# A change to a kernel

A Trainium2 kernel in raw Bass. Each change is traced through the code before it is run; then its result is given, and at the end why.

## The inputs

From the reference program:

~~~python
D_MODEL = 1024
BATCH = 1
SEQ = 512
DEPTH = 2
N_MIXERS = 2
N_LAYERS_A = (DEPTH + 1) // 2
N_LAYERS_B = DEPTH // 2
EPS = 1e-6
N_MOD = 6
MLA_HEADS = 16
Q_LORA = 512
KV_LORA = 256
QK_NOPE = 64
QK_ROPE = 32
V_HEAD = 64
ROPE_THETA = 10000.0
Q_BLOCK = 128
MASK_VALUE = -1e30
GDN_HEADS = 8
GDN_DK = 128
GDN_DV = 128
CONV_K = 4
CHUNK = 64
D_FF = 2816
N_EXPERTS = 8
TOP_K = 2
D_FF_EXPERT = 1408
MLA_IN = Q_LORA + KV_LORA + QK_ROPE
GDN_QKV = 2 * GDN_HEADS * GDN_DK + GDN_HEADS * GDN_DV
GDN_IN = GDN_QKV + GDN_HEADS * GDN_DV + 2 * GDN_HEADS
DEPTH_2 = 1
HEAD_DIM = 64
N_BRANCHES = 4
BRANCH_WIDTH = 256
RWKV_HEADS = 4
RWKV_WIDTH = RWKV_HEADS * HEAD_DIM
RWKV_DECAY_RANK = 64
RWKV_ICL_RANK = 64
RWKV_GATE_RANK = 128
RWKV_DECAY_SCALE = 0.606531
RWKV_LN_EPS = 64e-5
RWKV_COLS = 3 * RWKV_WIDTH + RWKV_DECAY_RANK + RWKV_ICL_RANK + RWKV_GATE_RANK
DIL_PATTERNS = ((128, 1), (512, 4), (2048, 16))
DIL_GROUPS = 3
DIL_HEADS_PER_GROUP = 4
DIL_QKV = DIL_HEADS * HEAD_DIM
def setup_inputs(seed=0):
    out = dict(first_inputs(seed))
    for name, value in second_inputs(seed + 1).items():
        if name != "x":
            out[name + "_2"] = value
    return out
def setup_inputs(seed=0):
    import zlib
    import numpy as np
    out = dict(_drawn_inputs(seed))
    spreads = {}
    factors = {'mla_q_norm': 6.69}
    for name, (base, spread) in spreads.items():
        noise = np.random.default_rng([zlib.crc32(name.encode()), seed]).standard_normal(out[name].shape)
        drawn = base * np.exp(spread * noise) if base else spread * noise
        out[name] = __import__('jax').numpy.asarray(drawn.astype(out[name].dtype))
    for name, factor in factors.items():
        out[name] = (out[name] * factor).astype(out[name].dtype)
    return out
~~~

## The kernel

This version passes the check below. Parts that the changes do not touch are left out, as marked.

~~~python
import math
from contextlib import ExitStack
import numpy as np
import concourse.bass as bass
from concourse import mybir
F32 = mybir.dt.float32
F32R = mybir.dt.float32r
I32 = mybir.dt.int32
ALU = mybir.AluOpType
ACT = mybir.ActivationFunctionType
AX = mybir.AxisListType.X
S = 512
P = 128
NEG = -1e30
FE = 1408
TILES = [-(-min(512, 1024 // (r + 1)) // 128) for r in range(8)]
BASE = [128 * sum(TILES[:r]) for r in range(8)]
ROWS = 128 * sum(TILES)
# ... lines 19 to 34 left out
    for _, k0, kc, m0, mw in pieces(K, M):
# ... lines 36 to 63 left out
    half = 16
# ... lines 65 to 186 left out
MUL, ADD, SUB, MAX, MIN = ALU.mult, ALU.add, ALU.subtract, ALU.max, ALU.min
GT, EQ = ALU.is_gt, ALU.is_equal
def stream():
# ... lines 190 to 193 left out
    def c(n):
        for _ in range(n):
            out.append(cond.pop(0))
# ... lines 197 to 211 left out
    turn = 0
# ... lines 213 to 245 left out
        self.h, self.name, self.core = nc.alloc_semaphore("s_" + name), name, core
        self.n, self.at, self.known, self.joined = 0, {}, known.get(name), 0
    def up(self, *events, by=1):
        self.n += by
        for e in events:
            self.at[(self.core.side, e) if self.core.side else e] = self.n
        return self.h, by
# ... lines 253 to 258 left out
        if not self.core.side and (1, event) in self.at:
# ... lines 260 to 268 left out
    def now(self):
        return self, self.n
class Seq:
    def __init__(self, eng):
        self.do, self.seen = eng, {}
    def wait_ge(self, *marks):
        for sem, value in marks:
            if value > self.seen.get(sem.name, 0):
                self.do.wait_ge(sem.h, value)
                self.seen[sem.name] = value
def tt(e, out, x, y, op):
    return e.do.tensor_tensor(out, x, y, op)
def ts(e, out, x, c0, c1, *ops):
    return e.do.tensor_scalar(out, x, c0, c1, *ops)
def stt(e, out, x, c, y, op0, op1):
    return e.do.scalar_tensor_tensor(out, x, c, y, op0, op1)
def act(e, out, x, f, **kw):
    return e.do.activation(out, x, f, **kw)
def free(use):
    return "free", use
# ... lines 289 to 291 left out
    def __init__(self, key, src, n, rs, gain, shift, dst, ring, src_ok, rs_ok, gain_ok=(), dst_ok=(), ring_ok=()):
        self.key, self.src, self.n, self.rs, self.gain, self.shift, self.dst, self.ring = key, src, n, rs, gain, shift, dst, ring
        self.src_ok, self.rs_ok, self.gain_ok, self.dst_ok, self.ring_ok = src_ok, rs_ok, gain_ok, dst_ok, ring_ok
class Core:
# ... lines 296 to 300 left out
        self.side = 0
        self.P, self.A, self.V, self.G = (self.sem(n) for n in ("matmuls", "scalar", "vector", "pool"))
        self.L = [self.sem(f"load{i}") for i in range(NST)]
# ... lines 304 to 307 left out
        self.place = {(n, i): k for k, (n, i, _) in enumerate(self.list)}
# ... lines 309 to 313 left out
        self.sent = 0
        self.expert = None
        self.use = {}
        self.prev = [None] * 8
        self.rot, self.turn = list(range(8)), 0
        self.memory()
    def sem(self, name):
        s = Sem(self.nc, name, self.known, self)
        self.sems.append(s)
        return s
    def at(self, name, shape, tile, dt=F32):
        return self.nc.alloc_sbuf_tensor_at(name, shape, dt, offset=BASE_SBUF + -(-int(tile * TILE) // 32) * 32)
    def memory(self):
        nc = self.nc
        self.ps = [nc.psum_tensor(f"ps{i}", [P, 512], F32).__enter__() for i in range(8)]
# ... lines 329 to 334 left out
        self.mod = [small[:, o + 48 * i:o + 48 * i + 48] for i in range(2)]
        self.col = small[:, o + 96:o + 160]
        self.cond = small[:, o + 160:o + 168]
        self.spare = small[:, o + 168:4096]
        self.heads = [(0, PRM[0][1]), (PRM[0][1], sum(w for _, w in PRM[0:3])), (n, n + sum(v.shape[1] for v in list(cst.values())[0:5]))]
        self.prm, o = {}, 0
# ... lines 341 to 354 left out
        self.sq = self.at("sq", [P, 512], 44)[:, :]
        part = self.at("part", [P, 2, 256], 45)
        self.part = [part[:, i, :] for i in range(2)]
    def c(self, n):
        return self.cst[n]
    def take(self, use, at=None):
        if at is None:
            at = self.rot[self.turn % len(self.rot)]
            self.turn += 1
        before, self.prev[at], self.use[self.side, use] = self.prev[at], use, at
        marks = [s(free(before)) for s in (self.A, self.V) if s.has(free(before))] if before else []
        assert marks or not before or self.A.known is None, (use, before)
        return self.ps[at], marks
    def bank(self, use):
        at = self.side, use
        return self.ps[self.use.get(at, self.known.get("use", {}).get(at, 0))]
    def banks(self, order):
        self.rot, self.turn = list(order), 0
    def size(self, i):
        name, n, _ = self.list[i]
        _, k0, kc, m0, mw = self.parts[name][n]
        return k0, kc, m0, mw
    def sync_load(self, upto):
        s = self.s
        while self.sent < min(upto, len(self.list)):
# ... lines 380 to 391 left out
            if name[:3] in ("gu1", "dn1"):
                src = self.d[name[:3]].rearrange("(e f) -> e f", e=8)[bass.DynSlice(self.expert[int(name[4:])], 1), off:off + P * w]
                src = src.rearrange("e (p n) -> (e p) n", p=P)
            else:
                src = self.d[name][off:off + P * w].rearrange("(p n) -> p n", p=P)
            s.do.dma_start(self.stage(i)[:, 0:w], src).then_inc(*self.load(i).up(i, by=16))
    def staging(self):
        self.slot, self.had, last, k, pool = [], [], {s: None for s in range(FIRST)}, FIRST, list(range(NST))
        self.opens, end = {}, None
        for i, (name, n, _) in enumerate(self.list):
# ... lines 402 to 419 left out
    def load(self, i):
        return (self.L + self.E + self.M)[self.slot[i]]
# ... lines 422 to 427 left out
        _, kc, _, mw = self.size(i)
# ... lines 429 to 432 left out
        _, kc, _, mw = self.size(i)
# ... lines 434 to 453 left out
        for j, half in list(self.due("a", name, n, more))[:halves]:
# ... lines 455 to 457 left out
        for j, half in list(self.due("v", name, n, more))[:halves]:
# ... lines 459 to 461 left out
        _, kc, _, mw = self.size(i)
# ... lines 463 to 465 left out
    def pe_gemm(self, key, name, ids, X, ok, at=(None, None), lead=1):
        p = self.p
        Xh, Xl = X
        KB = WSHAPE[name][0] // P
        got, ids = {}, list(ids)
        for first in [ids[0:lead]] + [[n] for n in ids[lead:]]:
            todo = []
            for n in first:
                i = self.place[name, n]
                k0, kc, m0, mw = self.size(i)
                if k0 == 0:
                    got.update({m0 + m: self.take((key, m0 + m), at[m]) for m in range(mw)})
                todo += [(n, i, m, kk) for m in range(mw) for kk in range(kc)]
            if first == ids[0:lead]:
                todo.sort(key=lambda o: (0, o[3]) if o[3] < 3 else (o[1], o[3]))
            for step, (n, i, m, kk) in enumerate(todo):
                k0, kc, m0, mw = self.size(i)
                hi, lo, wt = self.halved(i)
                q, (ps, vacant) = k0 + kk, got[m0 + m]
                wa, wb = hi[:, kk, m * P:(m + 1) * P], lo[:, kk, m * P:(m + 1) * P]
                if q == 0:
                    p.wait_ge(*vacant)
                p.wait_ge(wt(kk), *ok(q))
                self.mm(ps[:, :], wa, Xh[:, q, :], q == 0, False)
                self.mm(ps[:, :], wa, Xl[:, q, :], False, False)
                z = self.mm(ps[:, :], wb, Xh[:, q, :], False, q == KB - 1)
                if kk == kc - 1:
                    last = not any(o[0] == n for o in todo[step + 1:])
                    z.then_inc(*self.P.up(*([(key, m0 + m)] if q == KB - 1 else []), *([("w", i)] if last else [])))
                yield
# ... lines 496 to 512 left out
    def mm(self, out, lhsT, rhs, start=True, stop=True):
        return self.p.do.matmul(out, lhsT, rhs, start=start, stop=stop, skip_group_check=True)
# ... lines 515 to 517 left out
        v, V = self.v, self.V
# ... lines 519 to 531 left out
        use = ("mod", i, c)
        if (0, use) not in self.use:
# ... lines 534 to 539 left out
        ps = self.mod_bank(i, c)
# ... lines 541 to 548 left out
        ps = self.mod_bank(i, c)
# ... lines 550 to 555 left out
    def dve_mod(self, i, c, n=None):
        v, cols = self.v, slice(8 * c, 8 * c + 8)
        for o in range(4):
            v.wait_ge(self.P(("ada", i, 4 * c + o)))
        use = ("mod", i, c)
# ... lines 561 to 568 left out
    def gain(self, i, which):
        o = (i * 2 + (which > 0)) * 8
        return self.col[:, o:o + 8]
# ... lines 572 to 576 left out
        a, A = self.a, self.A
# ... lines 578 to 581 left out
        act(a, dst, dst, ACT.Exp, scale=-0.5, **kw).then_inc(*A.up(event))
    def pe_total(self, use, src, mark, ones=None, more=None):
        ps, vacant = self.take(use)
        ones = self.c("ones") if ones is None else ones
# ... lines 586 to 593 left out
    def dve_norm(self, N, after=None):
        v, V = self.v, self.V
# ... lines 596 to 613 left out
    def act_norm(self, N, after=None):
        a, A = self.a, self.A
# ... lines 616 to 640 left out
    def dve_add(self, key, m, src, g, mark, done=(), i=0, which=0):
        v, V = self.v, self.V
# ... lines 643 to 645 left out
        v, V = self.v, self.V
# ... lines 647 to 657 left out
class Mla:
    def mla(self):
        L = Space()
        L.X = tuple(self.at(n, [P, 8, 512], o, F32R) for n, o in (("xhi", 46), ("xlo", 54)))
        L.XK = tuple(t[:, 4:6, :] for t in L.X)
        L.V, L.O = self.at("mlav", [P, 4, 1024], 62), self.at("mlao", [P, 4, 1024], 70)
        L.raw = L.O[:, :, :].rearrange("p a b -> p (a b)").rearrange("p (m n) -> p m n", n=512)
        L.cs = self.at("rope", [P, 2, 512], 78)
        L.q = [self.at("mlaq", [96, 4, 512], 80)[:, i, :] for i in range(1)]
        q, k = self.at("mlaqh", [96, 4, 512], 80), self.at("mlakh", [96, 4, 512], 84)
        L.q, L.k = [q[:, i, :] for i in range(4)], [k[:, i, :] for i in range(4)]
        L.kr, L.tab = self.at("krope", [96, 512], 88)[:, :], self.at("tab", [P, 512], 89)[:, :]
        t, b, pt = self.at("tmp", [P, 4, 512], 90), self.at("prob", [P, 5, 512], 94), self.at("probt", [P, 4, 512], 99)
        L.tmp, L.sl, L.pt = [t[:, i, :] for i in range(4)], [b[:, i, :] for i in range(5)], [pt[:, i, :] for i in range(4)]
        L.rs, L.rq = L.sl[0], L.pt[0]
        L.XE = tuple(self.at(n, [P, 2, 512], o, F32R) for n, o in (("xkhi", 95), ("xklo", 97)))
        L.cols = [self.spare[:, 8 * i:8 * i + 8] for i in range(6)]
        L.scale = 96.0 ** -0.5
        L.raw_ok = lambda m: self.V(("win", "raw", m))
        L.n1 = Norm("n1", lambda m: self.x[:, m, :], 8, L.rs, self.gain(0, 0), self.mod[0][:, 0:8], L.X, L.tmp,
                    lambda m: [self.Dx("x")], [self.A("rs1")], [self.V(("n1", "gain"))],
                    (), [self.P(("sqx", 7))])
        L.nq = Norm("nq", lambda m: L.raw[:, m, :], 4, L.rq, self.prm["qn"], None, L.X, L.tmp,
                    lambda m: [L.raw_ok(m)], [self.A("rsq")], (), [self.P(("win", 6))], [self.V("krope"), self.P("sumq")])
        L.nk = Norm("nk", lambda m: L.raw[:, 4 + m, :], 2, L.rs, self.prm["kvn"], None, L.XE, [L.raw[:, 6, :], L.raw[:, 7, :]],
                    lambda m: [L.raw_ok(4 + m)], [self.A("rsk")])
# ... lines 684 to 694 left out
    def mla_pe(self, L):
        p, P_, A, V = self.p, self.P, self.A, self.V
        p.wait_ge(self.Dh[2]("constants head"))
        ps, vacant = self.take("sqx")
# ... lines 699 to 705 left out
        for step, _ in enumerate(self.pe_gemm("win", "win", (2, 0, 1, 3), L.X, self.normed("n1"))):
# ... lines 707 to 711 left out
        for _ in self.mla_project(L, 0):
# ... lines 713 to 722 left out
        def turn(n):
            w = (units[n][1] + 1) * P
            ps, vacant = self.take(("t", n))
            p.wait_ge(*vacant, A(("e", n)))
            for c in range(0, w, P):
                z = self.tr(ps[:, c:c + P], L.sl[n % 5][:, c:c + P])
            z.then_inc(*P_.up(("t", n)))
# ... lines 730 to 759 left out
        for _ in self.pe_gemm("wo", "wo", range(4), L.X, lambda q: [V(("ot", "l", q))]):
            pass
    def mla_act(self, L):
        a, A, P_, V = self.a, self.A, self.P, self.V
# ... lines 764 to 867 left out
        self.last_square = L.tmp[1], A(("wo", "q", 7))
    def rope_angles(self, L):
        v, V, A = self.v, self.V, self.A
# ... lines 871 to 1005 left out
class Ffn:
# ... lines 1007 to 1113 left out
    def ffn0_act(self, L):
# ... lines 1115 to 1120 left out
        def between(e, j):
# ... lines 1122 to 1124 left out
            elif 0 < n <= len(blank):
                a0 = blank[n - 1]
# ... lines 1127 to 1186 left out
    def ffn2_dve(self, L):
# ... lines 1188 to 1195 left out
        for m in range(8):
            y = L.acc[:, m, :]
            stt(v, y, y, self.prm["fpost"][:, m:m + 1], self.bank("f2sum")[:, :], MUL, MUL).then_inc(*V.up(("f2", "n", m)))
# ... lines 1199 to 1206 left out
class Gdn:
    LEVELS = (2, 4, 8, 16, 32, 64)
    def gdn(self):
# ... lines 1210 to 1239 left out
        self.banks(range(7))
        L.rounds = self.gdn_rounds()
        self.gdn_pe(L)
        self.gdn_act(L)
        self.gdn_dve(L)
# ... lines 1245 to 1251 stand in the diff
        self.gdn_out_pool(L)
        self.fence = [s.now() for s in (self.P, self.A, self.V, self.G)]
        self.x_ok = [self.V(("go", "x", 7))]
    def gdn_in_pe(self, L):
        p, P_, A = self.p, self.P, self.A
        self.pe_total("xs3", self.sq, self.V(("f0", "t", 6)), more=self.last_square)
        for _ in self.pe_gemm("gin", "gin", range(16), L.X, self.normed("n3"), lead=2):
            pass
# ... lines 1260 to 1269 left out
        self.mm(ps[:, 32:64], self.c("ones"), L.sm(1)).then_inc(*P_.up("gsum"))
    def gdn_in_act(self, L):
# ... lines 1272 to 1276 left out
        for n in range(16):
            self.act_ahead("gin", max(n, 1))
            for m in (2 * n, 2 * n + 1):
# ... lines 1280 to 1288 left out
                act(a, L.pad[m % 3][:, 4:516], self.bank(use)[:, :], ACT.Copy).then_inc(*A.up(free(use), ("padded", m)))
# ... lines 1290 to 1294 left out
        act(a, L.tmp[0][0:16, :], self.bank(("gba", 0))[0:16, :], ACT.Copy).then_inc(*A.up(free(("gba", 0)), "ba"))
        a.wait_ge(V("softplus"))
        act(a, L.sm(2), L.sm(2), ACT.Exp).then_inc(*A.up())
        a.wait_ge(A.now())
        act(a, L.sm(2), L.sm(2), ACT.Ln, bias=1.0).then_inc(*A.up("softplus"))
        act(a, L.sm(10)[:, 0:8], self.prm["alog"], ACT.Exp).then_inc(*A.up("alog"))
        act(a, L.s3(0), L.ba[:, :, 0:8], ACT.Exp, scale=-1.0).then_inc(*A.up("beta"))
        a.wait_ge(V("ksc"))
        act(a, L.sm(4), L.sm(4), ACT.Exp).then_inc(*A.up("ksc"))
        act(a, L.small[:, 5:7, :], L.small[:, 2:4, :], ACT.Exp).then_inc(*A.up("dec"))
# ... lines 1305 to 1369 left out
    def gdn_pe(self, L):
        p, P_, A, V, G = self.p, self.P, self.A, self.V, self.G
        done = self.gdn_ada(L)
        last = len(L.rounds) - 1
        tri, ident, ones = self.c("tri"), self.c("ident"), self.c("ones")
        p.wait_ge(*self.fence)
        for r, live in enumerate(L.rounds):
            for h, st in live:
# ... lines 1378 to 1380 left out
                S = [slice(c * P, (c + 1) * P) for c in range(4)]
# ... lines 1382 to 1446 left out
                elif st >= 17:
                    c, half = (0, 1) if st == 17 else ((st - 16) // 2, (st - 16) % 2)
# ... lines 1449 to 1475 left out
    def gdn_act(self, L):
# ... lines 1477 to 1481 left out
        for live in L.rounds:
            for h, st in live:
# ... lines 1484 to 1512 left out
                elif st >= 17:
                    c, half = (0, 1) if st == 17 else ((st - 16) // 2, (st - 16) % 2)
# ... lines 1515 to 1521 left out
    def gdn_dve(self, L):
# ... lines 1523 to 1530 left out
        for r, live in enumerate(L.rounds):
            for h, st in live:
# ... lines 1533 to 1535 left out
                idx = lambda c: slice(c * 8 + h, c * 8 + h + 1)
# ... lines 1537 to 1559 left out
                elif st >= 17:
                    c, half = (0, 1) if st == 17 else ((st - 16) // 2, (st - 16) % 2)
# ... lines 1562 to 1621 left out
    def gdn_out_pe(self, L):
        p, P_, V = self.p, self.P, self.V
        p.wait_ge(*self.fence)
        for h in range(8):
            ps, vacant = self.take(("go", "t", h))
            p.wait_ge((self.G if h % 3 == 2 else V)(("go", "o", h)), *vacant)
            for c in range(4):
# ... lines 1629 to 1636 stand in the diff
        act(a, L.sm(8), L.sm(8), ACT.Ln, bias=self.c("e6"), scale=1.0 / 128).then_inc(*A.up())
        a.wait_ge(A.now())
        act(a, L.sm(8), L.sm(8), ACT.Exp, scale=-0.5).then_inc(*A.up("go_rs"))
        for h in range(8):
            self.act_high("gy", L.X, h, L.tmp[h % 6], V(("gy", "r", h)))
        for n in range(4):
            self.act_ahead("go", n, n < 3)
# ... lines 1644 to 1646 left out
    def gdn_out_dve(self, L):
# ... lines 1648 to 1650 left out
        rsd = lambda h: L.sm(8)[:, h * 4:h * 4 + 4].unsqueeze(2).broadcast_to([P, 4, P])
        self.dve_gain("n4", 1, 3, "nf1")
        v.wait_ge(A("go_rs"))
        for h in range(8):
            O4 = c3(L.qkv[:, 16 + h, :])
            if h % 3 != 2:
                tt(v, O4, O4, rsd(h), MUL).then_inc(*V.up(("go", "o", h)))
            r, use = L.tmp[h % 6], ("go", "t", h)
# ... lines 1659 to 1666 stand in the diff
                    self.dve_sum("go", m - 1, L.tmp[0:2])
    def gdn_out_pool(self, L):
        g, G, A = self.g, self.G, self.A
        c3 = lambda ap: ap.rearrange("p (c i) -> p c i", c=4)
        g.wait_ge(*self.fence, A("go_rs"))
        for h in (2, 5):
            O4 = c3(L.qkv[:, 16 + h, :])
            rsd = L.sm(8)[:, h * 4:h * 4 + 4].unsqueeze(2).broadcast_to([P, 4, P])
            tt(g, O4, O4, rsd, MUL).then_inc(*G.up(("go", "o", h)))
class Moe:
    def moe(self):
        L = Space()
        L.X = tuple(self.at(n, [P, 8, 512], o, F32R) for n, o in (("mxhi", 46), ("mxlo", 54)))
        rows, t = self.at("mrows", [P, 4, 1024], 62), self.at("mtmp", [P, 8, 512], 70)
        L.rows, L.tmp = [rows[:, i, :] for i in range(4)], [t[:, i, :] for i in range(8)]
        L.H = tuple(self.at(n, [P, 11, 512], o, F32R) for n, o in (("mhhi", 78), ("mhlo", 89)))
        sm = self.at("msmall", [P, 516], 100)
        L.sm = sm[:, 0:384].rearrange("p (a n) -> p a n", a=12)
        L.s64, L.s8, L.came = sm[:, 384:448], sm[:, 448:496].rearrange("p (a n) -> p a n", a=6), sm[:, 496:516]
        L.f = lambda i: L.sm[:, i, :]
# ... lines 1687 to 1700 stand in the diff
        self.banks(range(4))
        self.route_pe(L)
        self.route_act(L)
        self.route_dve(L)
        self.route_pool(L)
        self.route_sync(L)
        self.banks(range(8))
# ... lines 1708 to 1712 left out
        self.combine_pe(L)
        self.combine_act(L)
        self.fence = [s.now() for s in (self.P, self.A, self.V, self.G)]
        self.x_ok = [self.V(("mo", "x", 7))]
# ... lines 1717 to 1766 stand in the diff
        v, V, P_, A = self.v, self.V, self.P, self.A
        f, s3, s8, s64 = L.f, L.s3, L.s8, L.s64
        m1, m2, m3 = L.m1, L.m2, L.m3
        v.wait_ge(*self.fence)
        v.do.tensor_copy(L.tok, self.c("tok")).then_inc(*V.up("tok"))
        gain = self.gain(1, 3)
# ... lines 1773 to 1806 stand in the diff
        run, key, rk = s8[:, 0, :], s8[:, 1, :], s8[:, 2, :]
        then(ts(v, run, tot(0), 1.0, None, MUL))
        for c in range(1, 4):
            then(tt(v, s64[:, 8 * c:8 * c + 8], s64[:, 8 * c:8 * c + 8], run, ADD))
            then(tt(v, run, run, tot(c), ADD))
        then(stt(v, key, run, 8.0, self.c("rank"), MUL, ADD))
# ... lines 1813 to 1816 left out
        then(v.do.tensor_reduce(rk, w64, AX, ADD))
        then(tt(v, w64, outer(rk), inner(self.c("io8")), EQ))
        then(tt(v, w64, w64, inner(self.c("base")), MUL))
        then(v.do.tensor_reduce(s8[:, 4, :], w64, AX, ADD))
        then(ts(v, s8[:, 4, :], s8[:, 4, :], 1.0, None, SUB))
        places = s64[:, 0:32].rearrange("p (c e) -> p c e", c=4)
        then(tt(v, places, places, s8[:, 4, :].unsqueeze(1).broadcast_to([P, 4, 8]), ADD))
# ... lines 1824 to 1860 stand in the diff
        for e in engines:
            e.wait_ge(self.V("flag"))
        flag = nc.values_load(L.flag[0:1, 0:1], min_val=0, max_val=1)
        before = [s.n for s in counts], self.sent, {k: set(x) for k, x in self.made.items()}, list(self.prev), self.turn
        loads = [s.n for s in self.L + self.M]
        seen = [dict(e.seen) for e in engines]
        self.side = 1
# ... lines 1868 to 1877 left out
        with nc.Else():
            self.experts_side(L, FEW)
            for e, s, value in zip(engines, counts, after):
                while s.n < value:
                    e.do.sem_inc(*s.up(by=min(value - s.n, 128)))
# ... lines 1883 to 1906 left out
        for e in (self.p, self.a, self.v, self.g):
            e.wait_ge(*all_done)
    def experts_pe(self, L, tiles):
        p, P_, A, V = self.p, self.P, self.A, self.V
# ... lines 1911 to 1917 stand in the diff
                    for m in range(q, q + 4):
                        k = self.tr(ps[:, (m - q) * P:(m - q + 1) * P], L.rows[i % 3][:, m * P:(m + 1) * P])
                    k.then_inc(*P_.up(("x", r, t, q)))
        def turn(r, j):
            n = tiles[r]
            ps, vacant = self.take(("h", r, j))
            p.wait_ge(*vacant)
            for t in range(n):
                if t % 2 == 0:
                    p.wait_ge(V(("z", r, j, t // 2)))
                k = self.tr(ps[:, t * P:(t + 1) * P], L.gate[L.z[r, j, t // 2] % 2][:, 256 + (t % 2) * P:384 + (t % 2) * P])
            k.then_inc(*P_.up(("h", r, j)))
# ... lines 1930 to 1968 left out
    def experts_act(self, L, tiles):
        a, A, P_, V = self.a, self.A, self.P, self.V
        def gather(r):
            for t in range(tiles[r]):
                for q in (0, 4):
                    use = ("x", r, t, q)
                    a.wait_ge(P_(use))
                    if r and q == 0 and t == 0:
                        a.wait_ge(P_(("w", self.place[f"gu1_{r - 1}", 10])))
                    act(a, L.X[0][:, q:q + 4, t * P:(t + 1) * P], self.bank(use)[:, :].rearrange("p (m n) -> p m n", m=4), ACT.Copy).then_inc(*A.up(("xh", r, t, q)))
        def turn(r, j):
            use = ("h", r, j)
            a.wait_ge(P_(use))
            if r and j == 0:
                a.wait_ge(P_(("w", self.place[f"dn1_{r - 1}", 7])))
            act(a, L.H[0][:, j, 0:tiles[r] * P], self.bank(use)[:, 0:tiles[r] * P], ACT.Copy).then_inc(*A.up(("hh", r, j)))
        gather(0)
        for r in range(8):
            n = tiles[r]
            for j in range(11):
                self.act_ahead(f"gu1_{r}", j)
                for i in range((n + 1) // 2):
# ... lines 1991 to 1994 left out
                    src = self.bank(use)[:, 0:256 * w].rearrange("p (t f) -> p t f", t=w)
                    act(a, L.gate[k % 2][:, 0:w * P].rearrange("p (t f) -> p t f", t=w), src[:, :, 0:P], ACT.Silu).then_inc(*A.up(("s", r, j, i)))
# ... lines 1997 to 2001 left out
            for m0 in range(4):
                for i in range(2):
                    self.act_ahead(f"dn1_{r}", 2 * m0 + i)
                for t in range(n):
# ... lines 2006 to 2010 left out
                    act(a, dst[:, 256 * (m0 % 2):256 * (m0 % 2) + 256], self.bank(use)[:, 0:256], ACT.Copy).then_inc(*A.up(free(use)))
                    if m0 % 2:
                        a0 = BASE[r] + t * P
                        a.wait_ge(A.now())
                        a.do.dma_start(self.d["yrows"][a0:a0 + P, 256 * (m0 - 1):256 * (m0 + 1)], dst).then_inc(*y.up(("y", r, m0 // 2, t), by=16))
    def experts_dve(self, L, tiles):
        v, V, P_, A = self.v, self.V, self.P, self.A
        def gather(r):
            for t in range(tiles[r]):
                for q in (0, 4):
# ... lines 2021 to 2023 left out
                    tt(v, l, self.bank(use)[:, :].rearrange("p (m n) -> p m n", m=4), h.bitcast(F32), SUB).then_inc(*V.up(("xl", r, t, q), free(use)))
        def turn(r, j):
            use, w = ("h", r, j), tiles[r] * P
            v.wait_ge(A(("hh", r, j)))
            tt(v, L.H[1][:, j, 0:w], self.bank(use)[:, 0:w], L.H[0][:, j, 0:w].bitcast(F32), SUB).then_inc(*V.up(("hl", r, j), free(use)))
        gather(0)
        for r in range(8):
            n = tiles[r]
            for j in range(11):
                self.dve_ahead(f"gu1_{r}", j)
                for i in range((n + 1) // 2):
                    w, k, use = min(2, n - 2 * i), L.z[r, j, i], ("gu", r, j, i)
                    src = self.bank(use)[:, 0:256 * w].rearrange("p (t f) -> p t f", t=w)
                    s, z = (L.gate[k % 2][:, c:c + w * P].rearrange("p (t f) -> p t f", t=w) for c in (0, 256))
                    v.wait_ge(A(("s", r, j, i)))
                    tt(v, z, s, src[:, :, P:256], MUL).then_inc(*V.up(("z", r, j, i), free(use)))
                if j:
                    turn(r, j - 1)
            if r < 7:
                gather(r + 1)
            turn(r, 10)
            for i in range(8):
# ... lines 2046 to 2066 stand in the diff
        g.wait_ge(self.P.now(), self.A.now(), self.V.now())
        for c in range(4):
            for n in range(2):
                at = bass.IndirectOffsetOnAxis(L.idx[:, 4 * n + c:4 * n + c + 1], 0)
                g.do.indirect_dma_start(L.sp[:, 2 * c + n, :], None, self.d["yrows"], at).then_inc(*self.Dg[2 * c + n].up("pair", by=16))
    def combine_dve(self, L):
        v, V = self.v, self.V
        v.wait_ge(V("shares"))
        for c in range(4):
            g1, g2 = L.sp[:, 2 * c, :], L.sp[:, 2 * c + 1, :]
            v.wait_ge(self.Dg[2 * c]("pair"))
            ts(v, g1, g1, L.e1[:, c:c + 1], None, MUL).then_inc(*V.up())
            v.wait_ge(self.Dg[2 * c + 1]("pair"), V.now())
            stt(v, g1, g2, L.e2[:, c:c + 1], g1, MUL, ADD).then_inc(*V.up(("sum", c)))
# ... lines 2081 to 2100 left out
    def pe_squares(self, use, ring):
        ps, vacant = self.take(use)
        self.p.wait_ge(*vacant)
        for m in range(8):
            self.p.wait_ge(self.A((use, "q", m)))
            self.mm(ps[:, :], self.c("ones"), ring[m % len(ring)], m == 0, m == 7).then_inc(*self.P.up((use, m), *([use] if m == 7 else [])))
# ... lines 2107 to 2121 left out
class Branches:
# ... lines 2123 to 2213 left out
    def units_pe(self, U, between=None):
# ... lines 2215 to 2221 left out
        def turn(n):
            W = U.width(n)
            p.wait_ge(A((U.key, "e", n)))
            for o in range(0, W, 512):
                w = min(512, W - o)
                ps, vacant = self.take((U.key, "t", n, o))
                p.wait_ge(*vacant)
                for c in range(0, w, P):
                    z = self.tr(ps[:, c:c + P], U.sl[n % len(U.sl)][:, o + c:o + c + P])
                z.then_inc(*P_.up((U.key, "t", n, o)))
# ... lines 2232 to 2354 left out
    def dilated_act(self, L, D):
        a, A, P_ = self.a, self.A, self.P
        a.wait_ge(*self.fence)
        def load(h):
            for g, tb in enumerate(D.tab[h % 2]):
                a.do.dma_start(tb, self.d["tab"][1 + 4 * g + h][:, 512 - tb.shape[1]:512]).then_inc(*self.Dd[h % 2][g].up(("tab", h, g), by=16))
# ... lines 2361 to 2643 left out
    def merge_act(self, L, M):
        a, A, V, G = self.a, self.A, self.V, self.G
        a.wait_ge(*self.fence)
        def load(m):
            i = (m - 1) % 4
            a.do.dma_start(M.g[i], L.gz[4 * m:4 * m + 4].rearrange("n p f -> p n f")).then_inc(*self.Dr[i].up(("gz", m), by=16))
# ... lines 2650 to 2712 left out
class Rwkv:
# ... lines 2714 to 2803 left out
    def rwkv_in_act(self, L, R):
# ... lines 2805 to 2824 left out
        for m in range(2):
# ... lines 2826 to 2840 left out
            for n in range(4):
                use = ("tm", m, n)
                a.wait_ge(P_(use))
                act(a, R.tm[:, n, :, m * P:(m + 1) * P], self.bank(use)[:, :].rearrange("p (i f) -> p i f", i=4), ACT.Copy,
                    scale=-1.0 if n == 1 else 1.0).then_inc(*A.up(free(use)))
# ... lines 2846 to 2900 left out
    def rwkv_solve_pe(self, L, R):
        p, P_, A, V, G = self.p, self.P, self.A, self.V, self.G
        S = [slice(i * P, (i + 1) * P) for i in range(4)]
# ... lines 2904 to 3199 left out
def program(nc, ins, items=None, stop=99):
    d = {n: nc.dram_tensor("in_" + n, v.shape, mybir.dt.from_np(v.dtype), kind="ExternalInput").ap() for n, v in ins.items()}
    d["hrows"] = nc.dram_tensor("hrows", (S, 1024), F32).ap()
# ... lines 3203 to 3218 left out
~~~

## The check

Each version is built for the chip and then run in the instruction-level simulator with its race detector on. The run must end, and the outputs must be finite and agree with the reference within bounds. A version can fail by a data race, a semaphore race, a deadlock, NaN or inf, wrong values, a read of memory that it has not written, or a refusal by the build. The simulator fills memory that was never written with NaN and refuses most reads of bytes that still belong to an earlier tile. The race detector takes semaphore waits and drains, with what follows from them, as order. Queue order serves between TensorE's matmuls and transposes, except in the row-tile case below; on another engine it does not order a compute instruction's write after an earlier compute instruction's read, whatever the distance. It also counts as data races, when nothing orders them, two engines on one PSUM bank and 32-partition quadrant, reads included; two matmuls from different row tiles of one tiling mode into one bank and quadrant; and two Pool instructions in which different Q7 cores both read or both write the same 16 partitions, the cores being counted from each operand's start partition. A wait on an engine's compute instruction covers its earlier compute instructions. Most reads of SBUF or PSUM bytes last written under another tensor's name are refused, padding included.

## Change 1, to the kernel above

~~~diff
--- before.py
+++ after.py
@@ -1245,7 +1245,9 @@
         self.gdn_pool(L)
         self.fence = [s.now() for s in (self.P, self.A, self.V, self.G)]
         L.X = tuple(self.at(n, [P, 8, 512], o, F32R) for n, o in (("gyhi", 46), ("gylo", 54)))
-        self.banks(range(8))
+        self.wrg, self.shifted, self.wrs = self.spare[:, 0:64], self.spare[:, 64:128], self.spare[:, 128:136]
+        self.count = self.at("count", [P, P], 101.25)[:, :]
+        self.banks(range(4))
         self.gdn_out_pe(L)
         self.gdn_out_act(L)
         self.gdn_out_dve(L)
@@ -1629,8 +1631,23 @@
                 s = slice(c * P, (c + 1) * P)
                 z = self.tr(ps[:, s], L.qkv[:, 16 + h, s])
             z.then_inc(*P_.up(("go", "t", h)))
-        for _ in self.pe_gemm("go", "go", range(4), L.X, lambda q: [V(("gy", "l", q))]):
-            pass
+        self.lb = [self.take(("lb", c), at=4 + c) for c in range(4)]
+        for k, _ in enumerate(self.pe_gemm("go", "go", range(4), L.X, lambda q: [V(("gy", "l", q))])):
+            if k == 32:
+                ps, vacant = self.take("count")
+                p.wait_ge(V("wrs"), *vacant)
+                self.mm(ps[:, 0:8], self.c("ones"), self.wrs)
+                self.mm(ps[:, P:2 * P], self.c("ones"), self.c("tri")).then_inc(*P_.up("count"))
+            elif k >= 48:
+                self.pe_scores((k - 48) // 4, k % 4)
+    def pe_scores(self, m, c):
+        p, (ps, vacant) = self.p, self.lb[c]
+        if m == 0:
+            p.wait_ge(*vacant)
+        p.wait_ge(self.V(("go", "x", m)))
+        z = self.mm(ps[:, 0:8], self.x[:, m, c * P:(c + 1) * P], self.wrg[:, 8 * m:8 * m + 8], m == 0, m == 7)
+        if m == 7:
+            z.then_inc(*self.P.up(("lb", c)))
     def gdn_out_act(self, L):
         a, A, V = self.a, self.A, self.V
         a.wait_ge(*self.fence)
@@ -1659,8 +1676,21 @@
             v.wait_ge(P_(use), *([V(("gy", "l", h - 6))] if h >= 6 else []))
             stt(v, r, self.bank(use)[:, :], self.prm["on"], L.sz[:, h, :], MUL, MUL).then_inc(*V.up(("gy", "r", h), free(use)))
             self.dve_low("gy", L.X, h, r, V.now())
+        by_block = lambda ap: ap.rearrange("p (m e) -> p m e", m=8)
+        col = lambda ap: ap.unsqueeze(2).broadcast_to([P, 8, 8])
         for n in range(4):
             self.dve_ahead("go", n, n < 3)
+            if n == 0:
+                v.wait_ge(V(("n4", "gain")), V(("mod", 1, 3)))
+                tt(v, by_block(self.wrg), by_block(self.prm["wr"]), col(self.gain(1, 3)), MUL).then_inc(*V.up("wrg"))
+                tt(v, by_block(self.shifted), by_block(self.prm["wr"]), col(self.mod[1][:, 24:32]), MUL).then_inc(*V.up())
+                v.wait_ge(V.now())
+                v.do.tensor_reduce(self.wrs, self.shifted.rearrange("p (m e) -> p e m", m=8), AX, ADD).then_inc(*V.up("wrs"))
+            elif n == 3:
+                b = self.bank("count")
+                v.wait_ge(P_("count"))
+                v.do.tensor_copy(self.shifted[:, 0:8], b[:, 0:8]).then_inc(*V.up("bias"))
+                v.do.tensor_copy(self.count, b[:, P:2 * P]).then_inc(*V.up("counted", free("count")))
             for m in (2 * n, 2 * n + 1):
                 self.dve_add("go", m, self.bank(("go", m))[:, :], self.mod[1][:, 16:24], P_(("go", m)), [free(("go", m))], 1, 2)
                 if m:
@@ -1687,14 +1717,17 @@
         L.s3 = lambda i: L.sm[:, i, :].rearrange("p (c e) -> p c e", c=4)
         L.m1, L.m2, L.m3 = L.sm[:, 8, 0:4], L.sm[:, 8, 4:8], L.sm[:, 8, 8:12]
         L.e1, L.e2 = L.sm[:, 9, 0:4], L.sm[:, 9, 4:8]
-        L.idx, L.ids, L.tok, L.ent, L.flag = (self.at(n, [P, w], 101.05 + o / 32, I32)[:, :] for n, w, o in (
-            ("idx", 8, 0), ("ids", 8, 1), ("tok", 4, 2), ("ent", 16, 3), ("flag", 1, 5)))
+        L.idx, L.ids, L.tok, L.ent, L.came0, L.flag = (self.at(n, [P, w], 101.05 + o / 32, I32)[:, :] for n, w, o in (
+            ("idx", 8, 0), ("ids", 8, 1), ("tok", 4, 2), ("ent", 16, 3), ("came0", 4, 4), ("flag", 1, 5)))
         L.rs, spare = self.at("mrs", [P, 512], 101.5)[:, :], self.at("mspare", [P, 512], 102.5)[:, :]
         L.gate = [L.tmp[6], L.tmp[7]]
         L.out = [self.sq, self.at("mout", [P, 512], 45)[:, :], L.rs, spare]
-        self.Dh = [self.sem(f"hrows{c}") for c in range(4)]
+        L.pick = [self.at(f"pick{n}", [P, 4, P], 78 + n)[:, :, :] for n in range(4)]
+        L.rows4, L.total, L.rst = rows, self.spare[:, 72:76], self.spare[:, 76:80]
+        self.Dh = [self.sem(f"hrows{c}") for c in range(2)]
+        self.Dahead = [self.sem(f"ahead{t}") for t in range(3)]
         self.Dsc = [self.sem(f"scatter{i}") for i in range(8)]
-        self.Dcame = [self.sem(f"came{i}") for i in range(2)]
+        self.Dcame = self.sem("came")
         self.Drow = {side: [self.sem(f"row{side}_{i}") for i in range(3)] for side in (1, 2)}
         self.Dy = {side: [self.sem(f"y{side}_{i}") for i in range(4)] for side in (1, 2)}
         self.Dg = [self.sem(f"gather{i}") for i in range(8)]
@@ -1717,50 +1750,65 @@
     def route_pe(self, L):
         p, P_, A, V = self.p, self.P, self.A, self.V
         p.wait_ge(*self.fence)
+        last, last_ok = self.last_square
+        blocks = [slice(c * P, (c + 1) * P) for c in range(4)]
+        for m in (4, 5):
+            for c in range(4):
+                self.pe_scores(m, c)
         self.pe_total("xs4", self.sq, V(("go", "t", 6)), more=self.last_square)
-        lb = [self.take(("lb", c), at=4 + c) for c in range(4)]
-        for m in range(8):
+        ps, vacant = self.take("total")
+        p.wait_ge(*vacant)
+        for c, s in enumerate(blocks):
+            self.mm(ps[:, c:c + 1], self.sq[:, s], self.c("ones")[:, 0:1], True, False)
+            z = self.mm(ps[:, c:c + 1], last[:, s], self.c("ones")[:, 0:1], False, True)
+        z.then_inc(*P_.up("total"))
+        for m in (6, 7):
+            for c in range(4):
+                self.pe_scores(m, c)
+        def turn(m):
             ps, vacant = self.take(("hr", m))
             p.wait_ge(A(("rn", m)), *vacant)
-            for c in range(4):
-                s = slice(c * P, (c + 1) * P)
-                if m == 0:
-                    p.wait_ge(*lb[c][1])
-                self.mm(lb[c][0][:, 0:8], L.tmp[m][:, s], self.prm["wr"][:, 8 * m:8 * m + 8], m == 0, m == 7)
+            for s in blocks:
                 z = self.tr(ps[:, s], L.tmp[m][:, s])
-            z.then_inc(*P_.up(("hr", m), *([("lb", c) for c in range(4)] if m == 7 else [])))
+            z.then_inc(*P_.up(("hr", m)))
+        for m in range(6):
+            turn(m)
         ps, vacant = self.take("ranks")
         p.wait_ge(V("taken"), *vacant)
         self.mm(ps[:, 0:32], self.c("tri"), L.f(6))
         self.mm(ps[:, 32:64], self.c("ones"), L.f(6)).then_inc(*P_.up("ranks"))
+        for m in (6, 7):
+            turn(m)
+        ps, vacant = self.take("came")
+        p.wait_ge(*vacant)
+        for n in range(4):
+            p.wait_ge(V(("pick", n)))
+            for c in range(4):
+                z = self.mm(ps[:, n:n + 1], L.pick[n][:, c, :], self.c("tok")[:, c:c + 1], c == 0, c == 3)
+            z.then_inc(*P_.up(("came", n)))
     def route_act(self, L):
-        a, A, P_, V, G = self.a, self.A, self.P, self.V, self.G
+        a, A, P_, V = self.a, self.A, self.P, self.V
         a.wait_ge(*self.fence)
         self.pin("natural_log_exp_and_others")
         self.act_rstd("xs4", 1024, "e6", L.rs, "rs4")
+        a.wait_ge(P_("total"))
+        act(a, L.rst, self.bank("total")[:, 0:4], ACT.Ln, bias=self.c("e6"), scale=1.0 / 1024).then_inc(*A.up(free("total")))
+        a.wait_ge(A.now())
+        act(a, L.rst, L.rst, ACT.Exp, scale=-0.5).then_inc(*A.up("rst"))
         def norm(m):
             r = L.tmp[m]
             a.wait_ge(V(("rn", m)))
             act(a, r, r, ACT.Identity, bias=self.mod[1][:, 24 + m:25 + m]).then_inc(*A.up(("rn", m)))
-        for m in range(3):
-            norm(m)
+        norm(0)
+        norm(1)
         for m in range(8):
-            if m + 3 < 8:
-                norm(m + 3)
+            if m + 2 < 8:
+                norm(m + 2)
             a.wait_ge(P_(("hr", m)))
-            for c in range(2):
-                act(a, L.rows[c][:, m * P:(m + 1) * P], self.bank(("hr", m))[:, c * P:(c + 1) * P], ACT.Copy).then_inc(
-                    *A.up(*([("hrow", m), free(("hr", m))] if c else [])))
-        for c in range(4):
-            a.wait_ge((A if c < 2 else V)(("hrow", 7)))
-            a.do.dma_start(self.d["hrows"][c * P:(c + 1) * P, :], L.rows[c]).then_inc(*self.Dh[c].up("hrows", by=16))
+            src = self.bank(("hr", m))[:, :].rearrange("p (c n) -> p c n", c=4)
+            act(a, L.rows4[:, :, m * P:(m + 1) * P], src, ACT.Copy).then_inc(*A.up(("hrow", m), free(("hr", m))))
         a.wait_ge(V("gap"))
         act(a, L.e2, L.m3, ACT.Exp).then_inc(*A.up("e2"))
-        for i in range(8):
-            a.wait_ge(self.Dsc[i]("sent"))
-        table = self.d["place"].rearrange("(p t) c -> p (t c)", p=P)
-        for i, (a0, a1) in enumerate(((0, TILES[0]), (TILES[0], ROWS // P))):
-            a.do.dma_start(L.came[:, a0:a1], table[:, a0:a1]).then_inc(*self.Dcame[i].up("came", by=16))
         self.pin("silu_and_others")
         a.wait_ge(*self.blank)
     def route_dve(self, L):
@@ -1773,34 +1821,31 @@
         v.wait_ge(A("rs4"), V(("n4", "gain")))
         def norm(m):
             stt(v, L.tmp[m], self.x[:, m, :], gain[:, m:m + 1], L.rs, MUL, MUL).then_inc(*V.up(("rn", m)))
-        for m in range(3):
-            norm(m)
-        for m in range(8):
-            if m + 3 < 8:
-                norm(m + 3)
-            v.wait_ge(A(("hrow", m)))
-            for c in range(2, 4):
-                v.do.tensor_copy(L.rows[c][:, m * P:(m + 1) * P], self.bank(("hr", m))[:, c * P:(c + 1) * P]).then_inc(
-                    *V.up(*([("hrow", m), free(("hr", m))] if c == 3 else [])))
+        norm(0)
+        norm(1)
         def then(z, *events):
             z.then_inc(*V.up(*events))
             v.wait_ge(V.now())
         wide = lambda ap: ap.unsqueeze(2).broadcast_to([P, 4, 8])
         rank = self.c("rank").unsqueeze(1).broadcast_to([P, 4, 8])
-        v.wait_ge(P_(("lb", 3)))
+        v.wait_ge(P_(("lb", 3)), A("rst"), V("bias"))
         for c in range(4):
-            then(v.do.tensor_copy(f(0)[:, 8 * c:8 * c + 8], self.bank(("lb", c))[:, 0:8]), free(("lb", c)))
-        def first(src, mx, cand, pick):
+            then(stt(v, f(0)[:, 8 * c:8 * c + 8], self.bank(("lb", c))[:, 0:8], L.rst[:, c:c + 1], self.shifted[:, 0:8], MUL, ADD), free(("lb", c)))
+        def first(src, mx, cand, pick, ms):
             then(v.do.tensor_reduce(mx, s3(src), AX, MAX))
             then(tt(v, s3(cand), s3(src), wide(mx), EQ))
+            norm(ms[0])
             then(tt(v, s3(cand), s3(cand), rank, MUL))
             then(v.do.tensor_reduce(m3, s3(cand), AX, MAX))
+            norm(ms[1])
             then(tt(v, s3(pick), s3(cand), wide(m3), EQ))
             then(stt(v, s3(pick), s3(cand), 0.0, s3(pick), GT, MUL))
-        first(0, m1, 1, 2)
+        first(0, m1, 1, 2, (2, 3))
         then(stt(v, f(3), f(2), -3e38, f(0), MUL, ADD))
-        first(3, m2, 4, 5)
+        first(3, m2, 4, 5, (4, 5))
         then(tt(v, f(6), f(2), f(5), ADD), "taken")
+        norm(6)
+        norm(7)
         v.wait_ge(P_("ranks"))
         then(v.do.tensor_copy(s64, self.bank("ranks")[:, 0:64]), free("ranks"))
         tot = lambda c: s64[:, 32 + 8 * c:40 + 8 * c]
@@ -1824,37 +1869,71 @@
         for n, pick in enumerate((2, 5)):
             then(tt(v, s3(7), places, s3(pick), MUL))
             then(v.do.tensor_reduce(s8[:, 5, 4 * n:4 * n + 4], s3(7), AX, ADD))
-        then(v.do.tensor_copy(L.idx, s8[:, 5, :]), "idx")
-        then(ts(v, L.ent[:, 0:8], L.idx, 127, None, ALU.bitwise_and))
-        then(ts(v, L.ent[:, 8:16], L.idx, 7, None, ALU.logical_shift_right))
-        then(stt(v, L.ent[:, 0:8], L.ent[:, 0:8], ROWS // P, L.ent[:, 8:16], MUL, ADD), "entries")
+        near = s64[:, 32:36]
+        then(tt(v, near, s8[:, 5, 0:4], s8[:, 5, 4:8], MIN))
+        then(ts(v, near, near, 1.0, None, ADD))
+        def pick(n):
+            then(tt(v, L.pick[n], self.count.unsqueeze(1).broadcast_to([P, 4, P]), near.unsqueeze(2).broadcast_to([P, 4, P]), EQ), ("pick", n))
+            if n < 3:
+                then(ts(v, near, near, 128.0, None, SUB))
+        def came(n):
+            v.wait_ge(P_(("came", n)))
+            v.do.tensor_copy(L.came0[:, n:n + 1], self.bank("came")[:, n:n + 1]).then_inc(*V.up(("came", n), *([free("came")] if n == 3 else [])))
+        pick(0)
+        pick(1)
         then(tt(v, w64, inner(rk), outer(self.c("io8")), EQ))
         then(tt(v, w64, w64, inner(self.c("io8")), MUL))
         then(v.do.tensor_reduce(s8[:, 3, :], w64, AX, ADD))
         then(v.do.tensor_copy(L.ids, s8[:, 3, :]), "ids")
+        came(0)
+        pick(2)
+        came(1)
+        pick(3)
+        came(2)
         then(tt(v, w64, outer(rk), inner(self.c("io8")), EQ))
         then(tt(v, w64, w64, inner(self.c("lim")), MUL))
         then(v.do.tensor_reduce(key, w64, AX, ADD))
         then(tt(v, key, run, key, GT))
         then(v.do.tensor_reduce(m3[:, 0:1], key, AX, MAX))
+        came(3)
         then(v.do.tensor_copy(L.flag, m3[:, 0:1]), "flag")
+        then(v.do.tensor_copy(L.idx, s8[:, 5, :]), "idx")
+        then(ts(v, L.ent[:, 0:8], L.idx, 127, None, ALU.bitwise_and))
+        then(ts(v, L.ent[:, 8:16], L.idx, 7, None, ALU.logical_shift_right))
+        then(stt(v, L.ent[:, 0:8], L.ent[:, 0:8], ROWS // P, L.ent[:, 8:16], MUL, ADD), "entries")
         then(tt(v, m3, m2, m1, SUB), "gap")
         v.wait_ge(A("e2"))
         then(ts(v, L.e1, L.e2, 1.0, None, ADD))
         then(v.do.reciprocal(L.e1, L.e1))
         then(tt(v, L.e2, L.e2, L.e1, MUL), "shares")
     def route_pool(self, L):
-        g, G, V = self.g, self.G, self.V
+        g, V = self.g, self.V
         g.wait_ge(*self.fence)
+        g.wait_ge(*[self.Dh[c]("hrows") for c in range(2)])
+        for t in range(3):
+            g.wait_ge(V(("came", t)))
+            at = bass.IndirectOffsetOnAxis(L.came0[:, t:t + 1], 0)
+            g.do.indirect_dma_start(L.rows[t], None, self.d["hrows"], at).then_inc(*self.Dahead[t].up("row", by=16))
         g.wait_ge(V("tok"), V("entries"), self.Dz[0]("vacant"))
         for c in range(4):
             for n in range(2):
                 at = bass.IndirectOffsetOnAxis(L.ent[:, 4 * n + c:4 * n + c + 1], 0)
                 g.do.indirect_dma_start(self.d["place"], at, L.tok[:, c:c + 1].bitcast(F32), None).then_inc(*self.Dsc[2 * c + n].up("sent", by=16))
+        for i in range(8):
+            g.wait_ge(self.Dsc[i]("sent"))
+        table = self.d["place"].rearrange("(p t) c -> p (t c)", p=P)
+        g.do.dma_start(L.came[:, TILES[0]:], table[:, TILES[0]:]).then_inc(*self.Dcame.up("came", by=16))
     def route_sync(self, L):
-        self.s.wait_ge(self.V("ids"))
-        self.expert = [self.nc.values_load(L.ids[0:1, r:r + 1], engines=[mybir.EngineType.SP], min_val=0, max_val=7) for r in range(8)]
+        s = self.s
+        for half in range(2):
+            cols = slice(512 * half, 512 * half + 512)
+            s.wait_ge(self.A(("hrow", 4 * half + 3)))
+            s.do.dma_start(self.d["hrows"].rearrange("(c p) f -> p c f", p=P)[:, :, cols], L.rows4[:, :, cols]).then_inc(*self.Dh[half].up("hrows", by=16))
+        s.wait_ge(self.V("ids"))
+        load = lambda r: self.nc.values_load(L.ids[0:1, r:r + 1], engines=[mybir.EngineType.SP], min_val=0, max_val=7)
+        self.expert = [load(0)]
         self.sync_load(self.place["gu1_0", 0] + NST)
+        self.expert += [load(r) for r in range(1, 8)]
     def experts(self, L):
         nc, engines = self.nc, (self.p, self.a, self.v, self.g, self.s)
         counts = (self.P, self.A, self.V, self.G)
@@ -1911,7 +1990,7 @@
         def gather(r):
             for t in range(tiles[r]):
                 i = L.slot[r, t]
-                p.wait_ge(self.Drow[self.side][i % 3](("row", r, t)))
+                p.wait_ge(self.Dahead[t]("row") if i < 3 else self.Drow[self.side][i % 3](("row", r, t)))
                 for q in (0, 4):
                     ps, vacant = self.take(("x", r, t, q))
                     p.wait_ge(*vacant)
@@ -2046,21 +2125,21 @@
                 self.dve_ahead(f"dn1_{r}", i)
     def experts_pool(self, L, tiles):
         g = self.g
-        for c in range(4):
-            g.wait_ge(self.Dh[c]("hrows"))
         for r in range(8):
-            g.wait_ge(self.Dcame[min(r, 1)]("came"))
             for t in range(tiles[r]):
                 i, n = L.slot[r, t], BASE[r] // P + t
-                if i >= 3:
-                    before = L.skeys[i - 3]
-                    g.wait_ge(self.P(("x", *before, 4)))
-                at = bass.IndirectOffsetOnAxis(L.came[:, n:n + 1].bitcast(I32), 0)
+                if i < 3:
+                    continue
+                if r:
+                    g.wait_ge(self.Dcame("came"))
+                g.wait_ge(self.P(("x", *L.skeys[i - 3], 4)))
+                rows = L.came0[:, t:t + 1] if r == 0 else L.came[:, n:n + 1].bitcast(I32)
+                at = bass.IndirectOffsetOnAxis(rows, 0)
                 g.do.indirect_dma_start(L.rows[i % 3], None, self.d["hrows"], at).then_inc(*self.Drow[self.side][i % 3].up(("row", r, t), by=16))
         for y in self.Dy[self.side]:
             g.wait_ge(y.now())
     def experts_sync(self, L):
-        self.s.wait_ge(self.Dh[3]("hrows"))
+        self.s.wait_ge(*[self.Dh[c]("hrows") for c in range(2)])
         self.sync_load(self.place["rw", 0] + NST)
     def combine_pool(self, L):
         g = self.g
~~~

### Trace

1. The hunks in order.
- gdn(): allocates `wrg`, `shifted`, `wrs` and `count`; PSUM rotation goes from 8 banks to 4.
- gdn_out_pe: `lb` takes banks 4..7; a "count" bank; score matmuls inside the `go` gemm (`pe_scores`).
- gdn_out_dve: builds weights, bias and count.
- moe(): adds `came0`, `pick` 0..3 at tiles 78..81, `rows4`, `total`, `rst`; `Dh` goes from 4 to 2; adds `Dahead`; one `Dcame`.
- route_pe: remaining scores, "total", `hr` turns, "ranks", "came".
- route_act: computes `rst`; copies all of `hr` itself.
- route_dve: biased scores, interleaved norms, `pick` and `came`.
- route_pool and route_sync: early gathers, table read, `hrows` stores.
- experts: gather waits adjusted.

2. Rotation in gdn_out, starting at turn 0. `("go","t",0..7)` take 0,1,2,3,0,1,2,3. With 16 steps per id, id 0 takes go 0,1 in banks 0,1; id 1 takes go 2,3 in 2,3; id 2 takes go 4,5 in 0,1. At `k == 32` id 2's takes are already made, so "count" gets bank 2, behind go 2. Go 6,7 then take banks 3,0. Can "count" block? It waits for V("wrs"), issued at n == 0, and for the release of go 2, issued at n == 1. Both depend only on gemm outputs 0..2, finished by k = 31. The DVE waits for P("count") at n == 3, later. No cycle.

3. Scores: k = 48..63 gives m = 0..3 and c = 0..3. They wait for `("go","x",m)` with m at most 3, produced from gemm outputs already complete. Route does m = 4..7. Each c has its own bank 4+c, with `start` only at m == 0, so no other group's `first_mm` clears its bits. "count" has two one-matmul groups in one bank; the second clears bits, not data, so columns 0:8 survive.

4. Bias algebra: `wrg` is gain times wr and `wrs` is the sum over m of shift times wr. The ones matmul sums partitions, and the stt forms score * `rst` + bias. `shifted[:, 0:8]` is overwritten only after P("count"), which followed V("wrs"), so the reduce has finished reading. This is the normalised score rewritten; values hold.

5. Is `count` right for the one-hot? `s8[:,4,:]` has 1.0 subtracted before joining the places, so the tri rank is inclusive and ones.T @ tri gives j + 1 in column j. `near` is place + 1, less 128 per round. TILES is 4,4,3,2,2,2,2,1, total 20, so rank 0 owns places 0..511 and four picks cover it. A token outside rank 0 has near above 512 and matches nothing. Unfilled places yield token 0, a valid row.

6. Route rotation: xs4 0, total 1, hr0 2, hr1 3, hr2 0, hr3 1, hr4 2, hr5 3, ranks 0, hr6 1, hr7 2, came 3. Deadlock test: ACT at m = 4 runs norm(6), needing V(("rn",6)). The DVE issues that after "taken" and before waiting for "ranks". PE turns 0..5 need rn up to 5, issued inside the two `first` calls. "ranks" needs hr2 released at ACT m = 2. "came" needs hr5 released at ACT m = 5, which needs norm(7), also before the ranks wait. No cycle.

7. "total" matmuls read `last` after xs4 has been signalled, while the DVE writes `L.tmp[0]` and `[1]` after A("rs4"), which follows only xs4. Does `last` share tiles 70..77? The lines that set `last_square` for "go" are left out, so this stays undecided.

8. "came", bank 3, PE side: for n = 0..3, `p.wait_ge(V(("pick", n)))`, then four matmuls into `ps[:, n:n+1]`, then `P_.up(("came", n))`. All four columns lie in one bank, over all 128 partitions. DVE side: `v.wait_ge(P_(("came", n)))`, then a copy of `self.bank("came")[:, n:n+1]`. DVE order is pick 0, pick 1, four ids operations, came 0, pick 2, came 1, pick 3, came 2, flag operations, came 3.

9. Is the copy of column n ordered against the matmuls of column n + 1?
- n = 0: the matmuls of column 1 wait for pick 1, issued before came(0). The copy waits only for P came 0. Neither waits for the other.
- n = 1: the matmuls of column 2 are released by pick 2. That pick precedes came(1), so it does not cover that copy; the copy waits only for P came 1.
- n = 2: pick 3 releases the matmuls of column 3, and came(2) follows pick 3 directly on the DVE with P came 2 as its wait. Again nothing orders them.

10. Do disjoint columns help? The Trainium skill's PSUM page says that a TensorE write and a VectorE read in one bank and 32-partition quadrant collide even at disjoint columns, and tells the author to guard by bank × quadrant. The check also counts two engines on one bank and quadrant, reads included. Could another wait order them? PE's only waits in this loop are pick n, after the initial `vacant`. The DVE's other waits in the stretch are on its own V. `free("came")` comes only at n == 3. The conflict stands. At pick 3 the timing is also tight: one completion releases both the PE matmuls and the DVE copy.

11. Remaining places. Pool gathers wait for both `Dh` and for V(("came", t)), so `hrows` is complete and the `rows4` stores have finished reading before `L.rows[t]` is overwritten. PE waits for `Dahead[t]` for slots 0..2, and later slots use `Drow` after the P mark of slot i - 3. `L.came` is read only for r at least 1, matching the shortened load. `came0` columns 0..3 are all written before "flag". `came0` at offset 4/32 tile sits between `ent` (64 bytes from 3/32) and `flag` at 5/32. `count` takes 512 bytes from 101.25 and ends at 101.5, where `mrs` begins.

12. Weighing: banks, queues and arithmetic close. The unordered pairs on the "came" bank are present on every schedule: column 1 matmuls with the column 0 copy, then 2 with 1, then 3 with 2. Step 7 could only add a second fault of the same class, a little earlier. The forecast is a data race in the form of a PSUM bank conflict between TensorE writes and DVE reads.

Verdict before the run: it fails with a data race (chance of passing: 6 in 100).

### Result

The version failed with a data race.

~~~text
PsumBankConflict: PSUM bank conflict (core 0): DVE READ(ps3) and the earlier PE WRITE(ps3) both use PSUM bank 3, partitions 0-31, and nothing orders them: the earlier instruction is PE instruction #4894 and engine DVE is only synchronized with PE instructions through #4890.
Prior Instruction I-10854 :  PE Matmult out=[dt.float32@ps3_set+1:[[512, 128], [1, 1]]] in=[dt.float32@small_49_set+3777:[[4096, 128], [1, 1]], dt.float32@pick1_10769_set+384:[[512, 128], [1, 128]]] start_tensor_calc=False stop_tensor_calc=True tile_size=(128, 128) tile_position=(0, 0)  update:S[s_matmuls]++1
Current Instruction I-11034 : DVE TensorCopy wait:S[s_matmuls]>=683 out=[dt.int32@came0_10763_set:[[4, 128], [1, 1]]] in=[dt.float32@ps3_set:[[512, 128], [1, 1]]]  update:S[s_vector]++1
~~~

## Trying a fix

Steps 8 to 10 found this fault. PE #4894 writes column 1 of ps3 from `pick1`; the DVE copy of column 0, waiting for 683, is covered only through #4890. Each column needs its own bank; banks 4..7 stand free after the `lb` copies.

~~~diff
--- before.py
+++ after.py
@@ -1780,8 +1780,7 @@
         for m in (6, 7):
             turn(m)
-        ps, vacant = self.take("came")
-        p.wait_ge(*vacant)
         for n in range(4):
-            p.wait_ge(V(("pick", n)))
+            ps, vacant = self.take(("came", n), at=4 + n)
+            p.wait_ge(V(("pick", n)), *vacant)
             for c in range(4):
                 z = self.mm(ps[:, n:n + 1], L.pick[n][:, c, :], self.c("tok")[:, c:c + 1], c == 0, c == 3)
@@ -1879,5 +1878,5 @@
         def came(n):
             v.wait_ge(P_(("came", n)))
-            v.do.tensor_copy(L.came0[:, n:n + 1], self.bank("came")[:, n:n + 1]).then_inc(*V.up(("came", n), *([free("came")] if n == 3 else [])))
+            v.do.tensor_copy(L.came0[:, n:n + 1], self.bank(("came", n))[:, n:n + 1]).then_inc(*V.up(("came", n), free(("came", n))))
         pick(0)
         pick(1)
~~~

Matmuls of column n go to bank 4 + n, after the release of `("lb", n)`, and the copy waits for their mark, so no copy shares a bank with later matmuls. The `lb` copies precede "taken", so no wait cycle arises. Experts wait for each `free(("came", n))`. The remaining risk is a later fault hidden by this one, in the gathers or the experts; the earlier norms had apparently already run. Chance of passing: 83 in 100.

The patched version passed the check.

The run confirms that a bank per column removes the race; the patched version was not run on a chip. The patch cures the fault: each column keeps only its own pick as trigger, and it costs three more banks for a while. "Each column needs its own bank" is too strong: one bank would do if PE awaited each copy before the next column's matmuls, at the price of that overlap. The printed lines show no other place.

## Why change 1 failed

The rule is in the check's text and on the Trainium skill's PSUM page: two engines must not use one bank and quadrant at once, even at disjoint columns. Before the change there was no "came" bank; tokens came back by DMA from the `place` table, and readers such as the "ranks" copy awaited all matmuls of their bank.

A chip is exposed too: the page says that overlap raises `PSUM_COLLISION` and mostly corrupts the read. Whether the accesses overlap there was not run.

The trace in hindsight. The forecast was right. Steps 8 to 10 decided it, and step 9's first bullet is the reported pair; step 6's rotation to bank 3 matches ps3.

One slip, harmless: step 6 says that turns 0..5 need rn up to 5, "issued inside the two `first` calls"; only 2 to 5 are, since `norm(0)` and `norm(1)` come earlier.

Step 7 rested on left-out lines and named no fault. The patched version keeps those lines, so the check found no race there. The deadlock, layout and arithmetic doubts closed in steps 2 to 6 and 11 are supported by the same pass, in the simulator only, save that step 6's last take, "came" in bank 3, is replaced by banks 4..7.

To carry over. When a change lets one engine fill columns of a PSUM tile while another drains earlier columns, check that each read is ordered against every other write in that bank and quadrant, not only against the column it reads.
